# A change to a kernel

A Trainium2 kernel in raw Bass. Each change is traced through the code before it is run; then its result is given, and at the end why.

## The inputs

From the reference program:

~~~python
D_MODEL = 1024
BATCH = 1
SEQ = 256
DEPTH = 2
DEC_BATCH = 8
DEC_SEQ = 4
PAST_LEN = 1024
PAGE_SIZE = 128
HG_HEADS = 4
HG_DIM = 128
HG_WIDTH = HG_HEADS * HG_DIM
SSM_HEADS = 8
SSM_HEAD_DIM = 64
SSM_WIDTH = SSM_HEADS * SSM_HEAD_DIM
SSM_GROUPS = 2
SSM_STATE = 128
SSM_CONV = 4
SSM_CONV_DIM = SSM_WIDTH + 2 * SSM_GROUPS * SSM_STATE
ATT_WINDOWS = (128, 512, 2048)
ATT_DILATIONS = (1, 4, 16)
ATT_N_GROUPS = 3
ATT_HEADS = 4
ATT_HEAD_DIM = 64
ATT_WIDTH = ATT_HEADS * ATT_HEAD_DIM
ATT_KEYS = 128
ATT_BLOCK = 128
ATT_SCALE = ATT_HEAD_DIM ** -0.5
SCAN_CHUNK = 64
OFF_HG = 0
OFF_SSM = OFF_HG + 4 * HG_WIDTH
OFF_ATT = OFF_SSM + SSM_WIDTH + SSM_CONV_DIM + SSM_HEADS
OFF_GATE = OFF_ATT + ATT_N_GROUPS * 3 * ATT_WIDTH
N_IN = OFF_GATE + 3 * D_MODEL
D_FF = 11 * D_MODEL // 4
N_EXPERTS = 8
TOP_K = 2
D_FF_EXPERT = 7 * D_MODEL // 2
N_DENSE = (DEPTH + 1) // 2
N_MOE = DEPTH // 2
EPS = 1e-6
kernel_name = 'hybrid_hgrn2_ssd_dilated_decoder_step'
~~~

The reference program's inputs, by name, type and shape:

~~~text
x_prompt: float32 [1, 256, 1024]
x_sample: float32 [8, 4, 1024]
state_hgrn: float32 [2, 8, 4, 128, 128]
state_ssm: float32 [2, 8, 8, 64, 128]
state_conv: float32 [2, 8, 3, 1024]
cache_kv_w128: float32 [2, 8, 128, 2, 4, 64]
cache_kv_w512: float32 [2, 8, 512, 2, 4, 64]
cache_kv_w2048: float32 [2, 8, 1024, 2, 4, 64]
w_in: float32 [2, 1024, 8968]
mix_norm: float32 [2, 1024]
hgrn_lb_logits: float32 [2, 512]
hgrn_norm: float32 [2, 128]
ssm_conv_w: float32 [2, 4, 1024]
ssm_conv_b: float32 [2, 1024]
ssm_dt_bias: float32 [2, 8]
ssm_a_log: float32 [2, 8]
ssm_d: float32 [2, 8]
ssm_norm: float32 [2, 512]
att_q_norm: float32 [2, 3, 64]
att_k_norm: float32 [2, 3, 64]
w_out_hgrn: float32 [2, 512, 1024]
w_out_ssm: float32 [2, 512, 1024]
w_out_att: float32 [2, 256, 1024]
w_o: float32 [2, 1024, 1024]
ffn_norm: float32 [2, 1024]
w_ffn_up: float32 [1, 1024, 5632]
w_ffn_down: float32 [1, 2816, 1024]
w_router: float32 [1, 1024, 8]
w_moe_up: float32 [1, 8, 1024, 7168]
w_moe_down: float32 [1, 8, 3584, 1024]
~~~

## The kernel

This version passes the check below. Parts that the changes do not touch are left out, as marked.

~~~python
from contextlib import ExitStack
import concourse.bass as bass
from concourse import mybir
F32 = mybir.dt.float32
I32 = mybir.dt.int32
U32 = mybir.dt.uint32
ALU = mybir.AluOpType
ACT = mybir.ActivationFunctionType
AX = mybir.AxisListType
P = 128
D = 1024
KT = D // P
TP, DB, DS = 256, 8, 4
TS = DB * DS
T = TP + TS
DEPTH = 2
# ... lines 17 to 20 left out
NEXP = 8
# ... lines 22 to 32 left out
BLK = [(0, 128), (128, 128), (256, 32)]
# ... lines 34 to 41 left out
CAP = 96
TT = CAP // 32
FA, FB = 512, 384
V_MIX, V_FFN, V_CW, V_CB, V_SN, V_HN, V_LB, V_QN, V_KN, V_N = 0, 8, 16, 48, 56, 60, 61, 65, 68, 71
# ... lines 46 to 52 left out
NS_MIX = NS_HG + NS_SSM + NS_AG + NS_OUT + NS_WO
NS_DUP, NS_DDN = NDT, 2 * KT
# ... lines 55 to 61 stand in the diff
    vexp_ready=4, s0_scaled=4, hg_osq=1, hg_rstd=1, hg_done=1,
    conv_done=1, conv_exp=1, xs_ready=1, conv_tail=1, z_exp=1, z_gated=1,
    dt_neg=1, dt_log=1, dt_cum=1, dt_exp=1, dt_ready=1,
    w_exp=8, w_ready=8, bexp_ready=2, h0_scaled=4, ep_ready=4,
    ssm_y=1, ssm_ysq=1, ssm_rstd=1, ssm_done=1,
# ... lines 67 to 72 stand in the diff
                   w_out_att, w_o, ffn_norm, w_ffn_up, w_ffn_down, w_router, w_moe_up, w_moe_down,
                   y_prompt, y_sample, p_hgrn, p_ssm, p_conv, p_kv128, p_kv512, p_kv2048,
                   s_hgrn, s_ssm, s_conv, s_kv128, s_kv512, s_kv2048):
    ctx = ExitStack()
    with ctx:
        def sb(name, shape, dt=F32):
            return ctx.enter_context(nc.sbuf_tensor(name, shape, dt))
        def sem(name):
            return ctx.enter_context(nc.semaphore(name))
        mem = sb("mem", [P, 18816 + 16384 + RING * SLAB])
        arena = mem[:, 0:18816]
# ... lines 84 to 86 left out
        xT = sb("xT", [P, KT, T])
        hflat = sb("hflat", [P, KT * T])
        hT = hflat[:, :].rearrange("p (k t) -> p k t", k=KT)
        MOE0 = 11136
        eslot = [mem[:, MOE0 + i * ESLAB:MOE0 + (i + 1) * ESLAB] for i in range(MRING)]
        def view(base, at, *shape):
            n = 1
            for s in shape:
                n *= s
            v = base[:, at:at + n]
            if len(shape) == 2:
                v = v.rearrange("p (a b) -> p a b", a=shape[0])
            elif len(shape) == 3:
                v = v.rearrange("p (a b c) -> p a b c", a=shape[0], b=shape[1])
            return v
# ... lines 102 to 160 left out
        pTn = view(arena, 9216 + 9 * P, AG, P)
        om = [view(arena, 9216 + 12 * P + 512 * i, 2, 256) for i in range(2)]
# ... lines 163 to 188 stand in the diff
        rstd = arena[:, 10836:10836 + T]
        assert 10836 + T <= MOE0
        sc = [view(arena, 16128, 1, 384), view(arena, 16512, 2, 384)]
        PT = [view(arena, 17280, 1, 384), view(arena, 17664, 2, 384)]
        ident = sb("ident", [P, P])
        ones = sb("ones", [P, P])
        pairs = sb("pairs", [P, P])
        lmask = sb("lmask", [P, 7, P])
        causal = sb("causal", [P, P])
# ... lines 198 to 206 left out
        iota = sb("iota", [P, P])
        dts = sb("dts", [SH, 5, T])
        vecs = sb("vecs", [P, DEPTH, V_N])
# ... lines 210 to 212 left out
        dskip = sb("dskip", [P, DEPTH, 4])
        ep = sb("ep", [P, 4, TS])
        col = sb("col", [P, 40])
# ... lines 216 to 225 stand in the diff
        bank_filled = [sem(f"bank_filled{i}") for i in range(8)]
        bank_drained = [sem(f"bank_drained{i}") for i in range(8)]
        slab_in = [sem(f"slab_in{i}") for i in range(RING)]
        st_out = sem("st_out")
        ident_ready, consts_ready, vecs_in, x_in = map(sem, ("ident_ready", "consts_ready", "vecs_in", "x_in"))
        lb_ready, wdt_in, cstate_in, stored = map(sem, ("lb_ready", "wdt_in", "cstate_in", "stored"))
        s0_in = [sem(f"s0_in{i}") for i in range(2)]
        h0_in = [sem(f"h0_in{i}") for i in range(2)]
        conv_out = [0] * DEPTH
        v_used, up_exp, a_ready, lb_exp = map(
            sem, ("v_used", "up_exp", "a_ready", "lb_exp"))
        stores = [0]
        k_in = [sem(f"k_in{i}") for i in range(5)]
        k_used, om_used = sem("k_used"), sem("om_used")
        act_order, dve_order, pool_order = sem("act_order"), sem("dve_order"), sem("pool_order")
        jobs, fills = {}, [0] * 8
        def job(key, b):
            assert key not in jobs, key
            jobs[key] = (b, fills[b])
            fills[b] += 1
# ... lines 246 to 255 left out
        def plan_mixer(L):
# ... lines 257 to 347 left out
            job(("oT", L), 4)
            for k in range(4):
                job(("oP", L, k), k)
            for m in range(KT):
# ... lines 352 to 357 stand in the diff
                for t in range(2):
                    acc_job(("up", L, s, t))
# ... lines 360 to 364 left out
        for L in range(DEPTH):
            job(("vecs", L), 4)
        for L in range(DEPTH):
            job(("dskip", L), 4)
        for L in range(DEPTH):
# ... lines 370 to 382 stand in the diff
        def filled(key):
            b, n = jobs[key]
            return bank_filled[b], n + 1
        def drained(key):
            b, n = jobs[key]
            return bank_drained[b], n + 1
        def psum(key):
            return bank[jobs[key][0]]
        KEY_BUFFER = [0, 1, 2, 0, 1, 2, 0, 1]
        VALUE_BUFFER = [2, 0, 1, 3, 4, 2, 0, 1]
        def cache_buffer(which, b):
            return (VALUE_BUFFER if which else KEY_BUFFER)[b]
        def cache_in(L, which, b):
            order = KEY_BUFFER + VALUE_BUFFER
# ... lines 397 to 405 left out
        slabs = []
# ... lines 407 to 433 left out
        for L in range(DEPTH):
# ... lines 435 to 440 left out
        def load_rounds(eng):
# ... lines 442 to 455 stand in the diff
            loop_raised[name] += 1
            return loop_signals[name], 1
        def expert(r, e):
            return r * NEXP + e
        def advance(eng, *names):
            for name in names:
                eng.sem_inc(loop_signals[name], LOOP[name])
# ... lines 463 to 470 left out
        slab_here = [sem(f"slab_here{i}") for i in range(MRING)]
# ... lines 472 to 483 left out
        def _(sp):
            issued = [0]
            def weights_until(n_end):
                for n in range(issued[0], n_end):
                    if n >= RING:
                        sp.wait_ge(*filled(last_use[n - RING]))
                    for c0, src in slabs[n]:
                        k, w = src.shape[1], src.shape[2]
                        sp.dma_start(slot[n % RING][:, c0:c0 + k * w].rearrange("p (k n) -> p k n", k=k),
                                     src).then_inc(slab_in[n % RING], 16)
                issued[0] = max(issued[0], n_end)
# ... lines 495 to 514 left out
            for L in range(DEPTH):
                vr = arena[:, 3 * D + P * L:3 * D + P * L + P]
                rows = [(V_MIX, mix_norm[L].rearrange("(a p) -> a p", p=P)),
# ... lines 518 to 530 left out
            for L in range(DEPTH):
# ... lines 532 to 610 left out
                for g, dst in enumerate((s_kv128, s_kv512, s_kv2048)):
                    store(dst[L].rearrange("b i two h d -> (b i) (two h d)"), kvtok[0:TS, 2, g, :])
# ... lines 613 to 621 stand in the diff
            with sp.Fori(0, nr) as r:
                for e in range(NEXP):
                    it = expert(r, e)
                    for n, (kind, k0, nk) in enumerate(eslabs):
# ... lines 626 to 642 left out
            sp.wait_ge(st_out, 16 * 2 * DEPTH)
            for i in range(2):
                sp.wait_ge(s0_in[i], 16 * 4 * DEPTH)
                sp.wait_ge(h0_in[i], 16 * 4 * DEPTH)
        @block.gpsimd
        def _(pool):
            count = [0]
            def step(ins):
                count[0] += 1
                ins.then_inc(pool_order, 1)
                pool.wait_ge(pool_order, count[0])
            def say(ins, name, L, k=1):
                ins.then_inc(*up(name))
                pool.wait_ge(*at(name, L, k))
# ... lines 657 to 755 left out
        def _(pe):
# ... lines 757 to 759 left out
            new_h = [None]
            def open_bank(key):
                b, n = jobs[key]
                assert opened[b] == n, key
                opened[b] += 1
                if n > 0:
                    pe.wait_ge(bank_drained[b], n)
                return bank[b]
            def close_bank(ins, key):
                ins.then_inc(bank_filled[jobs[key][0]], 1)
            def put(out, lhsT, rhs, start=True, stop=True):
                return mm(out, lhsT, rhs, start=start, stop=stop, skip_group_check=True)
            def turn(out, in_):
                k, m = in_.shape
                if m == P:
                    return nc.tensor.transpose(out, in_, ident[0:k, 0:k])
                return put(out, in_, ident[0:k, 0:k])
# ... lines 777 to 780 left out
            def contract(key, w, c0, nk, src, width=P):
                acc = open_bank(key)
# ... lines 783 to 790 stand in the diff
                for _ in products:
                    pass
            def proj_tile(L, t):
# ... lines 794 to 797 left out
                acc = open_bank(key)
# ... lines 799 to 805 stand in the diff
                        close_bank(ins, key)
                        n_slab[0] += t % 2
                    yield
            def proj_slab(L, keys, nk, src):
                w = take_slab(nk, P * len(keys))
                for i, key in enumerate(keys):
                    close_bank(contract(key, w, P * i, nk, src), key)
                n_slab[0] += 1
            def mean_over_features(L, which):
# ... lines 815 to 821 stand in the diff
                t0, n = BLK[blk]
                acc = open_bank(key)
                for i, m in enumerate(tiles):
                    ins = turn(acc[0:n, P * i:P * i + P], src[:, m, t0:t0 + n])
                    if i == len(tiles) - 1:
                        close_bank(ins, key)
                    yield
# ... lines 829 to 1131 left out
            def sample_scores(L, pair):
# ... lines 1133 to 1140 left out
                for g in (1, 2, 0):
                    for x in range(4):
                        kt_, p, rows = KTr[(2 * pair + x // 2) % 3], x % 2, slice(32 * x, 32 * x + 32)
# ... lines 1144 to 1182 left out
            def sample_new_values(L):
                oT = open_bank(("oT", L))
# ... lines 1185 to 1212 left out
            def sample_heads(L, pair):
                oT = psum(("oT", L))
# ... lines 1215 to 1223 left out
            def mixer(L):
# ... lines 1225 to 1273 left out
                pe.wait_ge(*drained(("oT", L)))
                n_slab[0] += 4
                proj_slab(L, [("out", L, 2, m) for m in range(KT)], 2, yall[:, 8:10, :])
                for s in range(NS_WO):
                    w = take_slab(KT, 256)
                    for i in range(2):
                        key = ("wo", L, 2 * s + i)
                        acc = open_bank(key)
                        for k in range(KT):
                            if s == 0 and i == 0:
# ... lines 1284 to 1293 stand in the diff
                        key = ("up", L, s, t)
                        close_bank(contract(key, w[:, KT * t:KT * t + KT, :], 0, KT, hT), key)
                    n_slab[0] += 1
                h = NDT // 2
                for m in range(KT):
                    acc = open_bank(("down", L, m))
                    for half in range(2):
                        w = take_slab(h, P)
                        for k in range(h):
                            if m == 0:
                                pe.wait_ge(*drained(("up", L, half * h + k, 1)))
# ... lines 1305 to 1317 left out
            pe.wait_ge(vecs_in, 16 * 14 * DEPTH)
# ... lines 1319 to 1329 left out
            for L in range(DEPTH):
                mixer(L)
                if L == 0:
# ... lines 1333 to 1369 stand in the diff
                        m = 4 * half + i
                        for b in range(3):
                            ins = put(bank[gate_bank[half]][:, CAP * i:CAP * i + CAP], htok[:, b, P * m:P * m + P],
                                      Pm[:, b, :], b == 0, b == 2)
                    ins.then_inc(*lup("m_gathered"))
            scatter_bank = up_bank + y_bank[0:1]
            def scatter(it, j):
                if j == 0:
                    pe.wait_ge(*lat("m_weights", it, TT))
                    pe.wait_ge(*lat("m_hid", it, 2 * TT))
                    pe.wait_ge(*lat("m_y", it, 2))
                for b in range(TT):
                    for q in range(4):
                        if j == 1 and b == 0:
                            pe.wait_ge(*lat("m_added", it, q + 1))
# ... lines 1385 to 1387 left out
                        if b == TT - 1:
                            ins.then_inc(*lup("m_scattered"))
            with pe.Fori(0, nr) as r:
                gather(expert(r, 0))
                for e in range(NEXP):
# ... lines 1393 to 1405 left out
                    def slab_down(n):
# ... lines 1407 to 1420 left out
                        ins.then_inc(*lup("m_slab"))
                    def turn_hidden(part):
                        ex, n, at0 = (exA, 4, 0) if part == "A" else (exB, 3, 4)
                        for i in range(n):
                            if i == 0:
                                pe.wait_ge(*lat("m_hid", it, TT * (1 if part == "A" else 2)))
# ... lines 1427 to 1429 left out
                            ins.then_inc(*lup("m_hidden"))
                    pe.wait_ge(*lat("m_hg", it, 2))
                    for n in range(4):
                        slab_product(n, gate_bank)
# ... lines 1434 to 1439 stand in the diff
                                    ins = turn(bank[up_bank[b]][:, t0:t0 + nt], Pc[0:nt, tb, b, :])
                            ins.then_inc(*lup("m_turned"))
                    pe.wait_ge(*lat("m_weights", it, TT))
                    for n in range(4, 8):
                        slab_product(n, up_bank)
                    pe.wait_ge(*lat("m_gated", it, TT))
                    for n in range(8, 11):
                        slab_product(n, gate_bank)
                        if n == 8:
                            pe.wait_ge(*lat("m_added", it - 1, 8))
                            turn_hidden("A")
                    pe.wait_ge(*lat("m_hidT", it, 3))
                    for n in range(11, 14):
                        slab_product(n, up_bank)
                    pe.wait_ge(*lat("m_hidT", it, 4))
                    for n in range(14, 21):
# ... lines 1456 to 1460 left out
                        if n == 17:
                            pe.wait_ge(*lat("m_hidT", it, 7))
# ... lines 1463 to 1465 left out
            pe.wait_ge(*lat("m_added", expert(nr - 1, NEXP - 1), 8))
# ... lines 1467 to 1470 left out
        def _(act):
            count = [0]
            def step(ins):
                count[0] += 1
                ins.then_inc(act_order, 1)
                act.wait_ge(act_order, count[0])
# ... lines 1477 to 1482 stand in the diff
            def fn(out, in_, f, **kw):
                return nc.scalar.activation(out, in_, f, **kw)
            def copy_out(out, key, src):
                act.wait_ge(*filled(key))
                empty(fn(out, src, ACT.Copy), key)
# ... lines 1488 to 1490 left out
            def features_mean(L, which):
                for half in range(2):
                    if L > 0 and which == 0:
                        act.wait_ge(*drained(("down", L - 1, 4 * half + 3)))
# ... lines 1495 to 1505 stand in the diff
                say(fn(dist[:, :, 0:w], dist[:, :, 0:w], ACT.Exp), "lvl_decay", L, i + 1)
# ... lines 1507 to 1713 left out
            def dense(L):
                features_mean(L, 1)
                for s in range(NS_DUP):
# ... lines 1717 to 1721 left out
                    fn(e, psum(key)[:, 0:T], ACT.Tanh, scale=0.5).then_inc(up_exp, 1)
# ... lines 1723 to 1745 left out
            for L in range(DEPTH):
# ... lines 1747 to 1763 stand in the diff
                for half in range(2):
                    act.wait_ge(*lat("m_gathered", it, half + 1))
                    fn(hg[:, 4 * half:4 * half + 4, :], bank[half][:, 0:4 * CAP].rearrange("p (a b) -> p a b", a=4),
                       ACT.Copy).then_inc(*lup("m_hg"))
            with act.Fori(0, nr) as r:
                gathered_out(expert(r, 0))
                for e in range(NEXP):
                    it = expert(r, e)
                    def gate_exp(part):
                        ex, f, n = (exA, FA, done_after["gA"]) if part == "A" else (exB, FB, done_after["gB"])
                        act.wait_ge(*lat("m_slab", it, n))
                        for b in range(TT):
                            fn(ex[:, b, :], bank[b][:, 0:f], ACT.Tanh, scale=0.5).then_inc(*lup("m_exp"))
                    def hidden_out(part):
                        n, at0 = (4, 0) if part == "A" else (3, 4)
                        for i in range(n):
                            act.wait_ge(*lat("m_hidden", it, at0 + i + 1))
                            fn(hidT[:, at0 + i, :, :].rearrange("p b c -> p (b c)"), bank[3 + i][:, 0:TT * P], ACT.Copy
                               ).then_inc(*lup("m_hidT"))
                    act.wait_ge(*lat("m_turned", it, 1))
                    for b in range(TT):
                        fn(Cm[:, b, :], bank[3 + b][:, 0:T], ACT.Copy).then_inc(*lup("m_weights"))
# ... lines 1786 to 1801 left out
        def _(dve):
            count = [0]
            ve = nc.vector
            def step(ins):
                count[0] += 1
                ins.then_inc(dve_order, 1)
                dve.wait_ge(dve_order, count[0])
            def say(ins, name, L, k=1):
                ins.then_inc(*up(name))
                dve.wait_ge(*at(name, L, k))
            def empty(ins, key):
                ins.then_inc(bank_drained[jobs[key][0]], 1)
                dve.wait_ge(*drained(key))
            def tt(out, a, b, op):
                return ve.tensor_tensor(out, a, b, op)
            def sigmoid_times(out, tanh, b):
                return ve.scalar_tensor_tensor(out, tanh, 1.0, b, ALU.add, ALU.mult)
            def halved(out, a, b, op):
                return ve.scalar_tensor_tensor(out, a, 0.5, b, ALU.mult, op)
# ... lines 1821 to 1832 stand in the diff
                dve.wait_ge(*at("hg_exp", L, 2))
# ... lines 1834 to 2122 left out
            def mixer(L):
# ... lines 2124 to 2173 left out
                for m in range(4, KT):
                    gated(1, m)
# ... lines 2176 to 2181 stand in the diff
                    say(tt(gates[:, m, :], gates[:, m, :], gates[:, 16 + m, :], ALU.add), "mixed_ready", L, m + 1)
                for m in range(KT):
# ... lines 2184 to 2189 stand in the diff
                    e = ffe[s % 4]
                    dve.wait_ge(up_exp, s + 1)
                    key = ("up", L, s, 0)
# ... lines 2193 to 2248 left out
            for L in range(DEPTH):
                dve.wait_ge(*drained(("vecs", L)))
# ... lines 2251 to 2264 left out
            step(tt(lb[:, 1, 0, :], s4, lbe[:, 0, :], ALU.subtract))
            step(ve.tensor_scalar(lb[:, :, 1, :], lb[:, :, 0, :], -1.0, 1.0, ALU.mult, ALU.add))
            for L in range(DEPTH):
# ... lines 2268 to 2275 stand in the diff
            empty(ve.tensor_copy(lg[0:TS, 2, :], psum(key)[0:TS, 16:24]), key)
# ... lines 2277 to 2324 stand in the diff
                    for q in range(4):
                        m = 2 * q + j
                        dve.wait_ge(*lat("m_scattered", it, 4 * j + q + 1))
                        tt(xT[:, m, :], xT[:, m, :], bank[3 + q][:, 0:T], ALU.add).then_inc(*lup("m_added"))
            with dve.Fori(0, nr) as r:
                order = [0]
# ... lines 2331 to 2343 stand in the diff
                                               .to_broadcast([n, TT, 4, 32]), comb[0:n, b, e:e + 1], None, ALU.mult)
                        if b < 2:
                            lstep(ins)
                    ins.then_inc(*lup("m_sel"))
                select(expert(r, 0), 0)
                for e in range(NEXP):
                    it = expert(r, e)
                    def gate(part):
                        ex, f, k0 = (exA, FA, 0) if part == "A" else (exB, FB, TT)
                        for b in range(TT):
                            x = ex[:, b, :]
                            dve.wait_ge(*lat("m_exp", it, k0 + b + 1))
                            sigmoid_times(x, x, bank[b][:, 0:f]).then_inc(*lup("m_gated"))
                    def hidden(part):
                        ex, f, k0 = (exA, FA, 0) if part == "A" else (exB, FB, TT)
                        dve.wait_ge(*lat("m_gated", it, k0 + TT))
                        dve.wait_ge(*lat("m_slab", it, done_after["u" + part]))
                        for b in range(TT):
                            halved(ex[:, b, :], ex[:, b, :], bank[3 + b][:, 0:f], ALU.mult).then_inc(*lup("m_hid"))
# ... lines 2363 to 2365 left out
                    if e < NEXP - 1:
                        select(it + 1, e + 1)
# ... lines 2368 to 2381 stand in the diff
        'ssm_dt_bias', 'ssm_a_log', 'ssm_d', 'ssm_norm', 'att_q_norm', 'att_k_norm', 'w_out_hgrn', 'w_out_ssm',
        'w_out_att', 'w_o', 'ffn_norm', 'w_ffn_up', 'w_ffn_down', 'w_router', 'w_moe_up', 'w_moe_down']
# ... lines 2384 to 2403 left out
~~~

## The check

Each version is built for the chip and then run in the instruction-level simulator with its race detector on. The run must end, and the outputs must be finite and agree with the reference within bounds. A version can fail by a data race, a semaphore race, a deadlock, NaN or inf, wrong values, a read of memory that it has not written, or a refusal by the build. The simulator fills memory that was never written with NaN and refuses most reads of bytes that still belong to an earlier tile.

## Change 1, to the kernel above

~~~diff
--- before.py
+++ after.py
@@ -55,7 +55,7 @@
 NS_DENSE = NS_DUP + NS_DDN
 SIG_MAX = 2.0 ** 62
 PER = dict(
-    x_squared=4, rstd_ready=2, h_ready=16,
+    x_squared=2, rstd_ready=1, h_ready=8,
     hg_exp=3, hg_plus=1, hg_sig=1, hg_clamped=1, hg_log=1, hg_gated=1, hg_zeroed=1,
     lvl_dist=8, lvl_decay=8, lvl_q=8, lvl_k=8,
     kd_dist=1, kd_decay=1, kd_ready=1, hg_tail=1, qe_ready=1,
@@ -67,6 +67,7 @@
     qk_sq=3, qk_rstd=3, qk_ready=3, sc_neg=8, sc_exp=8, sc_ready=8,
     qx_ready=1, ss_neg=1, ss_exp=1, ss_ready=1, two_summed=8, mixed_ready=8,
 )
+FFN_PER = dict(f_squared=2, f_rstd=1, f_ready=8)
 def hybrid_decoder(nc, x_prompt, x_sample, state_hgrn, state_ssm, state_conv, cache_kv_w128, cache_kv_w512,
                    cache_kv_w2048, w_in, mix_norm, hgrn_lb_logits, hgrn_norm, ssm_conv_w, ssm_conv_b,
                    ssm_dt_bias, ssm_a_log, ssm_d, ssm_norm, att_q_norm, att_k_norm, w_out_hgrn, w_out_ssm,
@@ -163,26 +164,28 @@
         assert 14592 + AG * 4 * P == 16128 and NKEY + AG * P <= 1400
         qsq = yall[:, 4:8, :]
         yrows = view(arena, 0, 3, D)
-        htok = view(arena, 0, 3, D)
-        Pm = view(arena, 3072, 3, CAP)
-        Pc = view(arena, 3360, 3, TT, P)
-        Cm = view(arena, 4512, TT, T)
-        hg = view(arena, 5376, KT, CAP)
-        exB = view(arena, 6144, TT, FB)
-        hidT = view(arena, 7296, 7, TT, P)
+        htok = view(arena, 6912, 3, D)
+        xsq = view(arena, 4608, KT, T)
+        hidT = view(arena, 0, 7, TT, P)
+        hg = view(arena, 2688, KT, CAP)
+        Pm = view(arena, 3456, 3, CAP)
+        Pc = view(arena, 3744, 3, TT, P)
+        Cm = view(arena, 4896, TT, T)
+        exB = view(arena, 5760, TT, FB)
         exA = view(hflat, 0, TT, FA)
         yb = view(hflat, TT * FA, TT, 256)
         lg = view(arena, 9984, 3, NEXP)
         top = view(arena, 10008, 3, NEXP)
         topi = view(arena, 10032, 3, NEXP).bitcast(U32)
         topf = view(arena, 10056, 3, NEXP)
-        pick = view(arena, 10080, 2, NEXP)
         chosen = view(arena, 10096, 3, NEXP)
         comb = view(arena, 10120, 3, NEXP)
         rank = view(arena, 10148, 3, NEXP)
-        rw = view(arena, 10176, 3, 4)
-        chosenT = arena[0:NEXP, 10188:10188 + T]
-        placeT = arena[0:NEXP, 10476:10476 + T]
+        rw = view(arena, 10176, 4, 3)
+        t_ln, t_rstd, t_root = (arena[:, 10192 + 4 * i:10195 + 4 * i] for i in range(3))
+        pick = view(arena, 10208, 3, 2, NEXP)
+        spread = view(arena, 10256, 3, NEXP)
+        route = arena[:, 9984:10280]
         rcount = arena[0:1, 10764:10768]
         wr = view(arena, 10768, KT, NEXP)
         rounds = arena[0:1, 10832:10833].bitcast(I32)
@@ -216,10 +219,17 @@
         eps = sb("eps", [P, 1])
         lbe = sb("lbe", [P, DEPTH, 4])
         bank = [ctx.enter_context(nc.psum_tensor(f"bank{i}", [P, 512], F32)) for i in range(8)]
-        signals = {name: sem(name) for name in PER}
-        raised = dict.fromkeys(PER, 0)
+        signals = {name: sem(name) for name in PER | FFN_PER}
+        raised = dict.fromkeys(PER | FFN_PER, 0)
         def at(name, L, k=1):
             return signals[name], L * PER[name] + k
+        def at_norm(name, L, which, k=1):
+            if which == 0:
+                return at(name, L, k)
+            return signals[FFN_NAME[name]], k
+        def norm_signal(name, which):
+            return FFN_NAME[name] if which else name
+        FFN_NAME = dict(x_squared="f_squared", rstd_ready="f_rstd", h_ready="f_ready")
         def up(name):
             raised[name] += 1
             return signals[name], 1
@@ -352,6 +362,12 @@
                 acc_job(("out", L, 2, m))
             for m in range(KT):
                 acc_job(("wo", L, m))
+                if L == DEPTH - 1 and m % 4 == 0:
+                    for b in range(3):
+                        job(("htok", b, m // 4), b)
+                if L == DEPTH - 1 and m == 0:
+                    job(("logits", 0), 3)
+                    job(("sums", 0), 4)
         def plan_dense(L):
             job(("norm", L, 1), 0)
             for s in range(NS_DUP):
@@ -370,13 +386,7 @@
             plan_mixer(L)
             if L == 0:
                 plan_dense(L)
-        job(("norm", 1, 1), 0)
-        for k in range(6):
-            job(("htok", k // 2, k % 2), 1 + k % 4)
-        job(("logits", 0), 5)
-        job(("choice", 0), 6)
-        job(("place", 0), 7)
-        job(("count", 0), 5)
+        job(("rank", 0), 4)
         for b in range(3):
             job(("y", b, 0), 2 * b % 4)
             job(("y", b, 1), 2 * b % 4 + 1)
@@ -442,14 +452,15 @@
             eng.wait_ge(rounds_ready, 1)
             return eng.value_load(rounds, min_val=1, max_val=-(-T // CAP))
         block = ctx.enter_context(nc.Block())
-        LOOP = dict(m_sel=1, m_gathered=2, m_hg=2, m_turned=1, m_weights=TT, m_scattered=8, m_added=8,
+        LOOP = dict(m_pick=1, m_sel=1, m_gathered=2, m_hg=2, m_turned=1, m_weights=TT, m_scattered=8, m_added=8,
                     m_slab=21, m_exp=2 * TT, m_gated=2 * TT, m_hid=2 * TT, m_hidden=7, m_hidT=7, m_y=2)
         loop_signals = {name: sem(name) for name in LOOP}
         loop_raised = dict.fromkeys(LOOP, 0)
-        htok_zeroed, w_router_in, rounds_ready, rank_moved, dve_loop, chosen_exp, chosen_exped, chosen_ready, places_ready = map(
-            sem, ("htok_zeroed", "w_router_in", "rounds_ready", "rank_moved", "dve_loop", "chosen_exp", "chosen_exped",
-                  "chosen_ready", "places_ready"))
-        NDVE = 5
+        (htok_zeroed, w_router_in, rounds_ready, rank_moved, dve_loop, top_apart, top_exp, chosen_ready, router_x,
+         router_sq, token_rstd) = map(
+            sem, ("htok_zeroed", "w_router_in", "rounds_ready", "rank_moved", "dve_loop", "top_apart", "top_exp",
+                  "chosen_ready", "router_x", "router_sq", "token_rstd"))
+        NDVE = 4 * NEXP + 7
         def lat(name, it, k):
             return loop_signals[name], (it + 1) * LOOP[name] + k
         def lup(name):
@@ -613,9 +624,10 @@
                 for b in range(5, DB):
                     sp.wait_ge(*values_used(L, b - 5))
                     load_cache(L, 1, b)
+            weights_until(len(slabs) - 1)
+            sp.wait_ge(*filled(("oT", DEPTH - 1)))
+            sp.dma_start(wr, w_router[0].rearrange("(k p) e -> p k e", p=P)).then_inc(w_router_in, 16)
             weights_until(len(slabs))
-            sp.wait_ge(*filled(("wo", 1, KT - 1)))
-            sp.dma_start(wr, w_router[0].rearrange("(k p) e -> p k e", p=P)).then_inc(w_router_in, 16)
             up_v = w_moe_up[0].rearrange("e (k p) n -> p e k n", p=P)
             down_v = w_moe_down[0].rearrange("e (k p) n -> p e k n", p=P)
             nr = load_rounds(sp)
@@ -783,8 +795,8 @@
                 wait_for_h, new_h[0] = new_h[0], None
                 for k in range(nk):
                     if wait_for_h:
-                        L, before = wait_for_h
-                        pe.wait_ge(*at("h_ready", L, before + k + 1))
+                        L, which = wait_for_h
+                        pe.wait_ge(*at_norm("h_ready", L, which, k + 1))
                     ins = put(acc[0:width, 0:T], w[:, k, c0:c0 + width], src[:, k, :], k == 0, k == nk - 1)
                 return ins
             def run(products):
@@ -799,7 +811,7 @@
                 wait_for_h, new_h[0] = new_h[0], None
                 for k in range(KT):
                     if wait_for_h:
-                        pe.wait_ge(*at("h_ready", L, wait_for_h[1] + k + 1))
+                        pe.wait_ge(*at_norm("h_ready", L, wait_for_h[1], k + 1))
                     c0 = P * (t % 2)
                     ins = put(acc[:, 0:T], w[:, k, c0:c0 + P], hT[:, k, :], k == 0, k == KT - 1)
                     if k == KT - 1:
@@ -815,7 +827,7 @@
                 acc = open_bank(("norm", L, which))
                 for k in range(KT):
                     if k % 4 == 0:
-                        pe.wait_ge(*at("x_squared", L, 2 * which + k // 4 + 1))
+                        pe.wait_ge(*at_norm("x_squared", L, which, k // 4 + 1))
                     ins = put(acc[:, 0:T], ones[:, :], hT[:, k, :], k == 0, k == KT - 1)
                 close_bank(ins, ("norm", L, which))
             def token_rows(key, src, blk, tiles):
@@ -1284,10 +1296,39 @@
                                 pe.wait_ge(*at("mixed_ready", L, k + 1))
                             ins = put(acc[:, 0:T], w[:, k, P * i:P * i + P], gates[:, k, :], k == 0, k == KT - 1)
                         close_bank(ins, key)
+                        m = 2 * s + i
+                        if L == DEPTH - 1 and m > 0:
+                            router_tile(m - 1)
                     n_slab[0] += 1
+                if L == DEPTH - 1:
+                    router_tile(KT - 1)
+            def router_tile(m):
+                if m == 0:
+                    pe.wait_ge(w_router_in, 16)
+                    open_bank(("logits", 0))
+                    open_bank(("sums", 0))
+                acc, sums = psum(("logits", 0)), psum(("sums", 0))
+                pe.wait_ge(router_x, m + 1)
+                for b, (t0, n) in enumerate(BLK):
+                    ins = put(acc[0:n, 8 * b:8 * b + 8], hT[:, m, t0:t0 + n], wr[:, m, :], m == 0 and b == 0,
+                              m == KT - 1 and b == 2)
+                if m == KT - 1:
+                    close_bank(ins, ("logits", 0))
+                pe.wait_ge(router_sq, m + 1)
+                for b, (t0, n) in enumerate(BLK):
+                    ins = put(sums[0:n, b:b + 1], xsq[:, m, t0:t0 + n], ones[:, 0:1], m == 0 and b == 0,
+                              m == KT - 1 and b == 2)
+                if m == KT - 1:
+                    close_bank(ins, ("sums", 0))
+                for b, (t0, n) in enumerate(BLK):
+                    key = ("htok", b, m // 4)
+                    rows = open_bank(key) if m % 4 == 0 else psum(key)
+                    ins = turn(rows[0:n, P * (m % 4):P * (m % 4) + P], hT[:, m, t0:t0 + n])
+                    if m % 4 == 3:
+                        close_bank(ins, key)
             def dense(L):
                 mean_over_features(L, 1)
-                new_h[0] = (L, KT)
+                new_h[0] = (L, 1)
                 for s in range(NS_DUP):
                     w = take_slab(2 * KT, P)
                     for t in range(2):
@@ -1333,37 +1374,24 @@
                     dense(L)
             pe.wait_ge(*drained(("wo", 1, KT - 1)))
             advance(pe, "m_slab")
-            mean_over_features(1, 1)
-            pe.wait_ge(*at("h_ready", 1, 2 * KT))
-            for k in range(6):
-                run(token_rows(("htok", k // 2, k % 2), hT, k // 2, range(4 * (k % 2), 4 * (k % 2) + 4)))
-            pe.wait_ge(w_router_in, 16)
-            acc = open_bank(("logits", 0))
-            for b, (t0, n) in enumerate(BLK):
-                for k in range(KT):
-                    ins = put(acc[0:n, 8 * b:8 * b + 8], hT[:, k, t0:t0 + n], wr[:, k, :], k == 0, k == KT - 1)
-            close_bank(ins, ("logits", 0))
-            acc = open_bank(("choice", 0))
+            acc = open_bank(("rank", 0))
             pe.wait_ge(chosen_ready, 1)
             for b, (t0, n) in enumerate(BLK):
-                ins = put(acc[0:NEXP, t0:t0 + n], chosen[0:n, b, :], ident[0:n, 0:n])
-            close_bank(ins, ("choice", 0))
-            acc = open_bank(("place", 0))
-            pe.wait_ge(places_ready, 1)
+                for c in range(b + 1):
+                    rows = P if c < b else n
+                    to = ones[0:P, 0:n] if c < b else causal[0:n, 0:n]
+                    put(acc[0:n, 8 * b:8 * b + 8], to, chosen[0:rows, c, :], b == 0, False)
             for b, (t0, n) in enumerate(BLK):
-                ins = put(acc[0:n, 8 * b:8 * b + 8], placeT[:, t0:t0 + n], ident[0:NEXP, 0:NEXP])
-            close_bank(ins, ("place", 0))
-            acc = open_bank(("count", 0))
-            close_bank(put(acc[0:1, 0:NEXP], chosenT[:, T - 1:T], ident[0:NEXP, 0:NEXP]), ("count", 0))
+                ins = put(acc[0:1, 32:32 + NEXP], ones[0:n, 0:1], chosen[0:n, b, :], False, b == 2)
+            close_bank(ins, ("rank", 0))
             for k in range(6):
                 pe.wait_ge(*drained(("htok", k // 2, k % 2)))
-            pe.wait_ge(*drained(("place", 0)))
-            pe.wait_ge(*drained(("count", 0)))
+            pe.wait_ge(*drained(("rank", 0)))
             advance(pe, "m_gathered", "m_turned", "m_hidden", "m_scattered")
             gate_bank, up_bank, y_bank = (0, 1, 2), (3, 4, 5), (6, 7)
             nr = load_rounds(pe)
             def gather(it):
-                pe.wait_ge(*lat("m_sel", it, 1))
+                pe.wait_ge(*lat("m_pick", it, 1))
                 pe.wait_ge(*lat("m_gated", it, 0))
                 for half in range(2):
                     for i in range(4):
@@ -1434,6 +1462,7 @@
                         if n < 2 and e > 0:
                             scatter(it - 1, n)
                         if n == 2:
+                            pe.wait_ge(*lat("m_sel", it, 1))
                             for b in range(TT):
                                 pe.wait_ge(*lat("m_added", it - 1, 5 + b))
                                 for tb, (t0, nt) in enumerate(BLK):
@@ -1477,6 +1506,9 @@
             def say(ins, name, L, k=1):
                 ins.then_inc(*up(name))
                 act.wait_ge(*at(name, L, k))
+            def say_norm(ins, name, L, which, k=1):
+                ins.then_inc(*up(norm_signal(name, which)))
+                act.wait_ge(*at_norm(name, L, which, k))
             def empty(ins, key):
                 ins.then_inc(bank_drained[jobs[key][0]], 1)
                 act.wait_ge(*drained(key))
@@ -1495,11 +1527,11 @@
                     if which == 1:
                         act.wait_ge(*drained(("wo", L, 4 * half + 3)))
                     m = slice(4 * half, 4 * half + 4)
-                    say(fn(hT[:, m, :], xT[:, m, :], ACT.Square), "x_squared", L, 2 * which + half + 1)
+                    say_norm(fn(hT[:, m, :], xT[:, m, :], ACT.Square), "x_squared", L, which, half + 1)
                 key = ("norm", L, which)
                 act.wait_ge(*filled(key))
                 empty(fn(rstd, psum(key)[:, 0:T], ACT.Ln, scale=1.0 / D, bias=eps[:, :]), key)
-                say(fn(rstd, rstd, ACT.Exp, scale=-0.5), "rstd_ready", L, which + 1)
+                say_norm(fn(rstd, rstd, ACT.Exp, scale=-0.5), "rstd_ready", L, which)
             def level_decay(L, i):
                 act.wait_ge(*at("lvl_dist", L, i + 1))
                 w = T if LEVELS[i] <= 16 else TP
@@ -1747,17 +1779,32 @@
                 mixer(L)
                 if L == 0:
                     dense(L)
-            features_mean(1, 1)
             act.wait_ge(htok_zeroed, 1)
-            for k in range(6):
-                b, half = k // 2, k % 2
-                n = BLK[b][1]
-                copy_out(htok[0:n, b, 512 * half:512 * half + 512], ("htok", b, half), psum(("htok", b, half))[0:n, :])
-            for b, (t0, n) in enumerate(BLK):
-                act.wait_ge(chosen_exp, b + 1)
-                ins = fn(rw[0:n, b, 0:1], rw[0:n, b, 0:1], ACT.Exp)
-                ins.then_inc(chosen_exped, 1)
-                act.wait_ge(chosen_exped, b + 1)
+            def token_copies(half):
+                for b, (t0, n) in enumerate(BLK):
+                    key = ("htok", b, half)
+                    copy_out(htok[0:n, b, 512 * half:512 * half + 512], key, psum(key)[0:n, :])
+            for m in range(KT):
+                act.wait_ge(*drained(("wo", 1, m)))
+                ins = fn(xsq[:, m, :], xT[:, m, :], ACT.Square)
+                ins.then_inc(router_sq, 1)
+                act.wait_ge(router_sq, m + 1)
+                if m == 5:
+                    token_copies(0)
+            step(fn(t_ln[:, 0:1], eps[:, :], ACT.Ln))
+            key = ("sums", 0)
+            act.wait_ge(*filled(key))
+            step(fn(t_ln[:, 0:2], psum(key)[:, 0:2], ACT.Ln, scale=1.0 / D, bias=eps[:, :]))
+            empty(fn(t_ln[0:TS, 2:3], psum(key)[0:TS, 2:3], ACT.Ln, scale=1.0 / D, bias=eps[0:TS, :]), key)
+            step(fn(t_root, t_ln, ACT.Exp, scale=0.5))
+            ins = fn(t_rstd, t_ln, ACT.Exp, scale=-0.5)
+            ins.then_inc(token_rstd, 1)
+            act.wait_ge(token_rstd, 1)
+            token_copies(1)
+            act.wait_ge(top_apart, 1)
+            ins = fn(rw[:, 0, :], rw[:, 0, :], ACT.Exp)
+            ins.then_inc(top_exp, 1)
+            act.wait_ge(top_exp, 1)
             advance(act, "m_hg", "m_exp", "m_hidT", "m_y")
             nr = load_rounds(act)
             def gathered_out(it):
@@ -1821,12 +1868,13 @@
             def plus(v, name, L, k=1):
                 say(ve.tensor_scalar(v, v, 1.0, SIG_MAX, ALU.add, ALU.min), name, L, k)
             def normalise(L, which):
-                dve.wait_ge(*at("rstd_ready", L, which + 1))
+                dve.wait_ge(*at_norm("rstd_ready", L, which))
                 v = V_MIX if which == 0 else V_FFN
                 for m in range(KT):
                     ins = ve.scalar_tensor_tensor(hT[:, m, :], xT[:, m, :], vecs[:, L, v + m:v + m + 1], rstd,
                                                   ALU.mult, ALU.mult)
-                    say(ins, "h_ready", L, KT * which + m + 1)
+                    ins.then_inc(*up(norm_signal("h_ready", which)))
+                    dve.wait_ge(*at_norm("h_ready", L, which, m + 1))
             def hgrn_inputs(L):
                 dve.wait_ge(*at("hg_exp", L, 1))
                 step(sigmoid_times(hgp[:, 0:4, :], qt, hgp[:, 0:4, :]))
@@ -2176,6 +2224,10 @@
                 for pair in range(4):
                     sample_heads(L, pair)
                 sample_output(L)
+                if L == DEPTH - 1:
+                    step(ve.memset(route, 0.0))
+                    ve.memset(htok[:, 2, :], 0.0).then_inc(htok_zeroed, 1)
+                    dve.wait_ge(htok_zeroed, 1)
                 for m in range(KT):
                     gated(2, m)
                     dve.wait_ge(*at("two_summed", L, m + 1))
@@ -2184,6 +2236,11 @@
                     key = ("wo", L, m)
                     dve.wait_ge(*filled(key))
                     empty(halved(xT[:, m, :], psum(key)[:, 0:T], xT[:, m, :], ALU.add), key)
+                    if L == DEPTH - 1:
+                        g = V_FFN + m
+                        ins = ve.tensor_scalar(hT[:, m, :], xT[:, m, :], vecs[:, L, g:g + 1], None, ALU.mult)
+                        ins.then_inc(router_x, 1)
+                        dve.wait_ge(router_x, m + 1)
             def dense(L):
                 normalise(L, 1)
                 for s in range(NS_DUP):
@@ -2268,8 +2325,6 @@
                 mixer(L)
                 if L == 0:
                     dense(L)
-            ve.memset(htok[:, 2, :], 0.0).then_inc(htok_zeroed, 1)
-            normalise(1, 1)
             key = ("logits", 0)
             dve.wait_ge(*filled(key))
             step(ve.tensor_copy(lg[:, 0:2, :].rearrange("p b e -> p (b e)"), psum(key)[:, 0:16]))
@@ -2277,48 +2332,30 @@
             for b, (t0, n) in enumerate(BLK):
                 step(ve.max(top[0:n, b, :], lg[0:n, b, :]))
                 step(ve.max_index(topi[0:n, b, :], top[0:n, b, :], lg[0:n, b, :]))
-                step(ve.tensor_copy(topf[0:n, b, :], topi[0:n, b, :]))
-                ins = tt(rw[0:n, b, 0:1], top[0:n, b, 1:2], top[0:n, b, 0:1], ALU.subtract)
-                ins.then_inc(chosen_exp, 1)
-                dve.wait_ge(chosen_exp, b + 1)
-                dve.wait_ge(chosen_exped, b + 1)
-                e1, den, p1, p2 = (rw[0:n, b, i:i + 1] for i in range(4))
-                step(ve.tensor_scalar(den, e1, 1.0, None, ALU.add))
-                step(ve.reciprocal(p1, den))
-                step(tt(p2, p1, e1, ALU.mult))
-                for i in range(2):
-                    step(ve.tensor_scalar(pick[0:n, i, :], iota[0:n, 0:NEXP], topf[0:n, b, i:i + 1], None, ALU.is_equal))
-                step(tt(chosen[0:n, b, :], pick[0:n, 0, :], pick[0:n, 1, :], ALU.add))
-                step(ve.tensor_scalar(comb[0:n, b, 0:NEXP], pick[0:n, 0, :], p1, None, ALU.mult))
-                ins = ve.scalar_tensor_tensor(comb[0:n, b, 0:NEXP], pick[0:n, 1, :], p2, comb[0:n, b, 0:NEXP], ALU.mult, ALU.add)
-                if b < 2:
-                    step(ins)
-                else:
-                    ins.then_inc(chosen_ready, 1)
-                    dve.wait_ge(chosen_ready, 1)
-            key = ("choice", 0)
+            step(ve.tensor_copy(topf.rearrange("p b e -> p (b e)"), topi.rearrange("p b e -> p (b e)")))
+            step(tt(pick, iota[:, 0:NEXP].unsqueeze(1).unsqueeze(1).to_broadcast([P, 3, 2, NEXP]),
+                    topf[:, :, 0:2].unsqueeze(3).to_broadcast([P, 3, 2, NEXP]), ALU.is_equal))
+            ins = tt(chosen, pick[:, :, 0, :], pick[:, :, 1, :], ALU.add)
+            ins.then_inc(chosen_ready, 1)
+            dve.wait_ge(chosen_ready, 1)
+            e1, den, p1, p2 = (rw[:, i, :] for i in range(4))
+            step(tt(e1, top[:, :, 1], top[:, :, 0], ALU.subtract))
+            dve.wait_ge(token_rstd, 1)
+            ins = tt(e1, e1, t_rstd, ALU.mult)
+            ins.then_inc(top_apart, 1)
+            dve.wait_ge(top_apart, 1)
+            step(ve.memset(Pm[:, 2, :], 0.0))
+            key = ("rank", 0)
             dve.wait_ge(*filled(key))
-            empty(ve.tensor_copy(placeT, psum(key)[0:NEXP, 0:T]), key)
-            step(ve.tensor_tensor_scan(chosenT, placeT, placeT, 0.0, ALU.add, ALU.max))
-            step(tt(placeT, placeT, chosenT, ALU.mult))
-            ins = ve.tensor_scalar(placeT, placeT, -1.0, None, ALU.add)
-            ins.then_inc(places_ready, 1)
-            dve.wait_ge(places_ready, 1)
-            key = ("place", 0)
-            dve.wait_ge(*filled(key))
-            step(ve.tensor_copy(rank[:, 0:2, 0:NEXP], psum(key)[:, 0:16].rearrange("p (b e) -> p b e", b=2)))
-            empty(ve.tensor_copy(rank[0:TS, 2, 0:NEXP], psum(key)[0:TS, 16:24]), key)
-            key = ("count", 0)
-            dve.wait_ge(*filled(key))
-            empty(ve.tensor_reduce(rcount[:, 0:1], psum(key)[0:1, 0:NEXP], AX.X, ALU.max), key)
+            step(tt(rank[:, 0:2, :], psum(key)[:, 0:16].rearrange("p (b e) -> p b e", b=2), chosen[:, 0:2, :], ALU.mult))
+            step(tt(rank[0:TS, 2, :], psum(key)[0:TS, 16:24], chosen[0:TS, 2, :], ALU.mult))
+            empty(ve.tensor_reduce(rcount[:, 0:1], psum(key)[0:1, 32:32 + NEXP], AX.X, ALU.max), key)
             step(ve.tensor_scalar(rcount[:, 1:2], rcount[:, 0:1], float(CAP), 1.0, ALU.is_gt, ALU.add))
-            step(ve.tensor_scalar(rcount[:, 2:3], rcount[:, 0:1], 2.0 * CAP, None, ALU.is_gt))
-            step(tt(rcount[:, 3:4], rcount[:, 1:2], rcount[:, 2:3], ALU.add))
-            ins = ve.tensor_copy(rounds, rcount[:, 3:4])
+            step(ve.scalar_tensor_tensor(rcount[:, 2:3], rcount[:, 0:1], 2.0 * CAP, rcount[:, 1:2], ALU.is_gt, ALU.add))
+            ins = ve.tensor_copy(rounds, rcount[:, 2:3])
             ins.then_inc(rounds_ready, 1)
             dve.wait_ge(rounds_ready, 1)
-            advance(dve, "m_sel", "m_weights", "m_gated", "m_hid", "m_added")
-            step(ve.memset(Pm[:, 2, :], 0.0))
+            advance(dve, "m_pick", "m_sel", "m_weights", "m_gated", "m_hid", "m_added")
             nr = load_rounds(dve)
             def add_scattered(it):
                 for j in range(2):
@@ -2331,13 +2368,28 @@
                 def lstep(ins):
                     order[0] += 1
                     ins.then_inc(dve_loop, 1)
-                    dve.wait_ge(dve_loop, r * (NEXP * NDVE) + order[0])
+                    dve.wait_ge(dve_loop, r * NDVE + order[0])
+                def weights():
+                    dve.wait_ge(top_exp, 1)
+                    lstep(ve.tensor_scalar(den, e1, 1.0, None, ALU.add))
+                    lstep(ve.reciprocal(den, den))
+                    lstep(tt(p1, den, t_root, ALU.mult))
+                    lstep(tt(p2, p1, e1, ALU.mult))
+                    lstep(tt(comb, pick[:, :, 0, :], p1.unsqueeze(2).to_broadcast([P, 3, NEXP]), ALU.mult))
+                    lstep(tt(spread, pick[:, :, 1, :], p2.unsqueeze(2).to_broadcast([P, 3, NEXP]), ALU.mult))
+                    lstep(tt(comb, comb, spread, ALU.add))
                 def select(it, e):
                     dve.wait_ge(*lat("m_gathered", it - 1, 2))
                     dve.wait_ge(*lat("m_turned", it - 1, 1))
                     for b, (t0, n) in enumerate(BLK):
-                        lstep(ve.tensor_scalar(Pm[0:n, b, :], iota[0:n, 0:CAP], rank[0:n, b, e:e + 1], None,
-                                               ALU.is_equal))
+                        ins = ve.tensor_scalar(Pm[0:n, b, :], iota[0:n, 1:CAP + 1], rank[0:n, b, e:e + 1],
+                                               t_rstd[0:n, b:b + 1], ALU.is_equal, ALU.mult)
+                        if b < 2:
+                            lstep(ins)
+                    ins.then_inc(*lup("m_pick"))
+                    dve.wait_ge(*lat("m_pick", it, 1))
+                    if e == 0:
+                        weights()
                     for b, (t0, n) in enumerate(BLK):
                         ins = ve.tensor_scalar(Pc[0:n, b, :, :].rearrange("p b (q t) -> p b q t", q=4),
                                                Pm[0:n, b, :].rearrange("p (b t) -> p b t", b=TT).unsqueeze(2)
@@ -2368,14 +2420,14 @@
                     hidden("A")
                     gate("B")
                     hidden("B")
-                assert order[0] == NEXP * NDVE, order
+                assert order[0] == NDVE, order
                 add_scattered(expert(r, NEXP - 1))
                 dve.wait_ge(*lat("m_sel", expert(r, NEXP - 1), 1))
                 for b, (t0, n) in enumerate(BLK):
                     ve.tensor_scalar(rank[0:n, b, :], rank[0:n, b, :], float(-CAP), None, ALU.add
                                      ).then_inc(rank_moved, 1)
                 dve.wait_ge(rank_moved, r * 3 + 3)
-        assert raised == {k: DEPTH * v for k, v in PER.items()}, {k: v for k, v in raised.items() if v != DEPTH * PER[k]}
+        assert raised == {k: DEPTH * v for k, v in PER.items()} | FFN_PER, raised
         assert loop_raised == {k: NEXP * v for k, v in LOOP.items()}, loop_raised
 _INS = ['x_prompt', 'x_sample', 'state_hgrn', 'state_ssm', 'state_conv', 'cache_kv_w128', 'cache_kv_w512',
         'cache_kv_w2048', 'w_in', 'mix_norm', 'hgrn_lb_logits', 'hgrn_norm', 'ssm_conv_w', 'ssm_conv_b',
~~~

### Trace

1. Hunks in order.
- PER is halved for `x_squared`, `rstd_ready` and `h_ready`; FFN_PER is added.
- The MoE views move: htok 6912, xsq 4608 (new), hidT 0, hg 2688, Pm 3456, Pc 3744, Cm 4896, exB 5760. `rw` becomes [4,3]; `t_ln`, `t_rstd`, `t_root`, a larger `pick`, `spread` and `route` are new; chosenT and placeT go.
- `at_norm` and `norm_signal` are added.
- Plan: htok in banks 0-2, logits in 3, sums and then rank in 4.
- LOOP gains `m_pick`; NDVE becomes 39; single semaphores change.
- SP loads `wr` earlier.
- PE: norm waits, `router_tile`, the rank group, and gather on `m_pick`.
- ACT: per-tile squares, token copies, token rstd, exp.
- DVE: memsets, `router_x`, batched top-2, rank, `weights`, `select`.

2. Layout. hidT is 7·3·128 = 2688 and ends at 2688. hg adds 768 (3456), Pm 288 (3744), Pc 1152 (4896), Cm 864 (5760), exB 1152 (6912), htok 3072 (9984). xsq spans 4608 to 6912 and overlaps Pc's tail, Cm and exB. `rw` ends at 10188; the three t_ tiles sit at 10192, 10196 and 10200, each 3 wide; pick is 10208-10256, spread 10256-10280. `route` covers 9984-10280. wr is 10768-10832 and rounds is 10832. No two values live together collide.

3. Norm counters. The mixer norm of layer L raises x_squared twice, rstd_ready once and h_ready 8 times; `at` gives L·8+k, so layer 1 waits 9..16. The FFN norm now runs only for L=0: f_squared 2, f_rstd 1, f_ready 8, matching FFN_PER and the final assert. `new_h[0] = (L, 1)` now carries `which`, and both readers use it so. The mixer's own setting is left out; an old "before" of 0 equals `which` 0.

4. Is the router order free of deadlock? PE closes wo 1, then runs router_tile(0), which needs w_router_in, router_x 1 and router_sq 1. SP issues wr after slab len-2. With four wo slabs, even a ring of two would make that slab wait only on wo 1, already closed. DVE raises router_x m+1 right after draining wo m. ACT squares m after the same drain. Middle trip: router_tile(4) follows wo 5 and opens ("htok", b, 1), which needs ("htok", b, 0) drained. ACT does that at m == 5 after `drained(("wo", 1, 5))`, and wo 5 was closed before router_tile(4) began. router_tile(3), which fills the first half, was issued after wo 4. Last trip: router_tile(7) needs router_x 8 and router_sq 8, both free of PE's later work. No cycle.

5. Accumulation bits. Logits: start only at m=0, b=0, written on 128 partitions, so by the Trainium skill's PSUM page the whole bank's bits clear on all four quadrants. Columns 8:16 and 16:24 then overwrite once and accumulate over m. Sums work the same with columns 0, 1, 2. Rank: the start is b=0, c=0 only; b=1 writes 8:16 twice, b=2 writes 16:24 three times, and the count writes 32:40 three times, first over clear bits. Transposes have banks 0-2 to themselves.

6. Do acc jobs share banks 0-4? The plan lists htok after wo 0, while PE opens it after wo 1, so a shared bank could trip `assert opened[b] == n`. The bank list of `acc_job` is left out. oT sits in 4 and oP in 0-3 while accumulators run around them, which fits a separate set but does not prove it.

7. Old contents. xsq is written by ACT after `drained(("wo", 1, m))`. DVE reads of gates rows 16 and up finish before its first wo drain; PE reads only gates rows 0-7 for wo. gates' base is left out; at 0, rows 16-23 are 4608-6912 exactly. hT's last projection readers precede wo 0 on PE, and DVE waits on filled wo 0 before writing hT.

8. The early memsets at 8960-9984 and 9984-10280 come after `sample_output(L)` but before `gated(2, m)`. Does PE still read there? Its later operands are yall[:, 8:10, :] and gates. yall's place is left out. The sample buffers around 9216-10752 feed oT, which `sample_output` has consumed. wr overlaps om[0] (10752-11264), and SP waits for `filled(("oT", DEPTH - 1))`; om's last reader is also unprinted. No printed line shows a clash.

9. Unwritten bytes. For b=2 rows 32-127, `route` zeroes lg, top, topi, topf, rank and t_ln. The whole-tile `tensor_copy`, pick and Exp therefore read defined data. t_ln there is 0, so t_root and t_rstd are 1. chosen becomes 2 at expert 0 in those rows, but every matmul takes `chosen[0:n, 2, :]` with n=32, and c<b uses only c = 0 or 1. htok[:, 2] and Pm[:, 2] are zeroed in full before PE gathers with K=128. ACT waits on htok_zeroed before copying.

10. Arithmetic. htok now holds x·g without rstd. Pm holds rstd, so the gather is normalised. e1 = exp((top1-top0)·rstd). p1 = root/(1+e1), p2 = p1·e1, and Pc = Pm·comb, so rstd·root cancels. `pick` compares iota 0..7; `select` compares iota 1..96 with an inclusive rank. Unchosen tokens give 0 or, after the shift by -96, negative: no match. The causal fill is left out; an inclusive triangle either way gives distinct ranks 1..count.

11. Operands. The pick tt has three free dims on each side, all SBUF from partition 0. The rank tt has one PSUM input. Two pointer scalars in `select` are both fp32, so they have the same dtype, as the Trainium skill's VectorE page requires. ACT and PE operands are ordinary.

12. Loop counts. Each select has 2+2 lsteps, over 8 selects 32, plus 7 in `weights` = 39 = NDVE; round r waits r·39 + order. m_pick: advance 1, then 2 at it=0, matching (0+1)·1+1. The 8 raises match the assert. Pc of the next expert waits on m_turned, and PE now waits m_sel before the turn. Round 2 recomputes den from the untouched e1 and rewrites only DVE-read tiles.

13. Bank hand-over to the loop. PE waits for wo 7, all six htok and rank. DVE waits for its own logits drain before rank's drain, so bank 3 follows; opening rank waited for ACT's sums drain. t_rstd reaches DVE through token_rstd, e1 through top_exp, chosen through chosen_ready.

14. Everything printed closes. The riskiest new access is the xsq/htok/route placement during layer 1's wo; xsq closes on `act.wait_ge(*drained(("wo", 1, m)))`, while the memset rests on yall lying elsewhere. A pass is the likelier outcome; the residual risks are wrong values or a race from that overlap.

Verdict before the run: it passes the check (chance of passing: 72 in 100).

### Result

The version passed the check.

## Why change 1 passed

A near version failed with a data race:

~~~text
PsumBankConflict: PSUM bank conflict (core 0): Activation READ(bank3) and the earlier DVE READ(bank3) both use PSUM bank 3, partitions 0-31, and nothing orders them: the earlier instruction is DVE instruction #854 and engine Activation is only synchronized with DVE instructions through #853.
Prior Instruction I-18271 : DVE TensorCopy wait:S[bank_filled3]>=64 out=[dt.float32@mem_set+9984:[[43392, 128], [1, 16]]] in=[dt.float32@bank3_set:[[512, 128], [1, 16]]]  update:S[dve_order]++1
[cut]
~~~

From that version to this one (the hunks that bear on the fault; 4 others are left out):

~~~diff
--- before.py
+++ after.py
@@ -368,4 +368,5 @@
                 if L == DEPTH - 1 and m == 0:
                     job(("logits", 0), 3)
+                    job(("sums", 0), 4)
         def plan_dense(L):
             job(("norm", L, 1), 0)
@@ -1306,13 +1307,18 @@
                     pe.wait_ge(w_router_in, 16)
                     open_bank(("logits", 0))
-                acc = psum(("logits", 0))
+                    open_bank(("sums", 0))
+                acc, sums = psum(("logits", 0)), psum(("sums", 0))
                 pe.wait_ge(router_x, m + 1)
                 for b, (t0, n) in enumerate(BLK):
-                    ins = put(acc[0:n, 8 * b:8 * b + 8], hT[:, m, t0:t0 + n], wr[:, m, :], m == 0 and b == 0, False)
+                    ins = put(acc[0:n, 8 * b:8 * b + 8], hT[:, m, t0:t0 + n], wr[:, m, :], m == 0 and b == 0,
+                              m == KT - 1 and b == 2)
+                if m == KT - 1:
+                    close_bank(ins, ("logits", 0))
                 pe.wait_ge(router_sq, m + 1)
                 for b, (t0, n) in enumerate(BLK):
-                    ins = put(acc[0:n, 24 + b:25 + b], xsq[:, m, t0:t0 + n], ones[:, 0:1], False, m == KT - 1 and b == 2)
+                    ins = put(sums[0:n, b:b + 1], xsq[:, m, t0:t0 + n], ones[:, 0:1], m == 0 and b == 0,
+                              m == KT - 1 and b == 2)
                 if m == KT - 1:
-                    close_bank(ins, ("logits", 0))
+                    close_bank(ins, ("sums", 0))
                 for b, (t0, n) in enumerate(BLK):
                     key = ("htok", b, m // 4)
@@ -1788,8 +1793,8 @@
                     token_copies(0)
             step(fn(t_ln[:, 0:1], eps[:, :], ACT.Ln))
-            key = ("logits", 0)
+            key = ("sums", 0)
             act.wait_ge(*filled(key))
-            step(fn(t_ln[:, 0:2], psum(key)[:, 24:26], ACT.Ln, scale=1.0 / D, bias=eps[:, :]))
-            step(fn(t_ln[0:TS, 2:3], psum(key)[0:TS, 26:27], ACT.Ln, scale=1.0 / D, bias=eps[0:TS, :]))
+            step(fn(t_ln[:, 0:2], psum(key)[:, 0:2], ACT.Ln, scale=1.0 / D, bias=eps[:, :]))
+            empty(fn(t_ln[0:TS, 2:3], psum(key)[0:TS, 2:3], ACT.Ln, scale=1.0 / D, bias=eps[0:TS, :]), key)
             step(fn(t_root, t_ln, ACT.Exp, scale=0.5))
             ins = fn(t_rstd, t_ln, ACT.Exp, scale=-0.5)
@@ -2324,5 +2329,5 @@
             dve.wait_ge(*filled(key))
             step(ve.tensor_copy(lg[:, 0:2, :].rearrange("p b e -> p (b e)"), psum(key)[:, 0:16]))
-            step(ve.tensor_copy(lg[0:TS, 2, :], psum(key)[0:TS, 16:24]))
+            empty(ve.tensor_copy(lg[0:TS, 2, :], psum(key)[0:TS, 16:24]), key)
             for b, (t0, n) in enumerate(BLK):
                 step(ve.max(top[0:n, b, :], lg[0:n, b, :]))
~~~

The tightest place is the end of `router_tile(KT - 1)`, when DVE copies the logits while ACT takes `Ln` of the sums of squares. This version plans `job(("logits", 0), 3)` and `job(("sums", 0), 4)`. DVE therefore reads bank 3 and ACT reads bank 4, and these two reads need no order between them.

The near version put both results in bank 3. ACT read `psum(key)[:, 24:26]` and DVE read `psum(key)[:, 0:16]`, each after only `filled(("logits", 0))`. The message names an Activation read and DVE `TensorCopy` #854 into `mem_set+9984`, which is `lg`, both on bank 3, partitions 0-31. Different columns do not help: by the Trainium skill's PSUM page, two engines on one bank and quadrant collide, reads against reads included. Message and page agree.

The later user of bank 4 is ordered too. ACT's last `Ln`, the second that reads bank 4, carries `empty(..., key)` for `("sums", 0)`, and `open_bank(("rank", 0))` waits for that drain before PE writes. DVE reads rank only after `filled(key)`. The logits drain now sits on DVE's last copy of `lg`.

On a chip. No chip run of this version is shown, and a pass in the simulator leaves that open.

The trace in hindsight. Step 13 came nearest to the deciding point: "opening rank waited for ACT's sums drain" closes the reuse of bank 4. With step 1's "logits in 3, sums and then rank in 4" it holds the needed facts. No step, however, asks whether ACT and DVE read one bank at the same time, which is the near version's fault. Steps 6, 7 and 8 rested on left-out lines: the banks of `acc_job`, the base of `gates`, the place of `yall` and the last reader of `om`. Step 10 left the `causal` fill unseen. The pass settles these for the simulator: the `opened` assert held, no race was found on the early memsets or `wr`, and the ranks gave right values.

To carry over. When a change accumulates two results for different engines at the end of one PE sequence, check that they lie in different PSUM banks or that a semaphore orders the two readers. Disjoint columns of one bank and quadrant do not separate ACT and DVE, even for reads.
